# A change to a kernel

A Trainium2 kernel in raw Bass. Each change is traced through the code before it is run; then its result is given, and at the end why.

## The inputs

From the reference program:

~~~python
D_MODEL = 1024
BATCH = 1
SEQ = 256
DEPTH = 1
GRID_W = 64
CTX_LEN = 256
HEAD_DIM = 64
A_HEADS = 8
A_KV_HEADS = 2
A_GROUP = A_HEADS // A_KV_HEADS
A_WIDTH = A_HEADS * HEAD_DIM
B_HEADS = 4
B_V_DIM = 2 * HEAD_DIM
B_WIDTH = B_HEADS * B_V_DIM
N_BRANCH = 2
A_Q_COLS = A_HEADS * HEAD_DIM
A_KV_COLS = A_KV_HEADS * HEAD_DIM
B_QK_COLS = B_HEADS * 2 * HEAD_DIM
IN_SPLIT = [A_Q_COLS, A_KV_COLS, A_KV_COLS, B_QK_COLS, B_QK_COLS, B_WIDTH, D_MODEL, D_MODEL]
IN_COLS = sum(IN_SPLIT)
IN_OFFSETS = [int(v) for v in np.cumsum(IN_SPLIT)[:-1]]
ROPE_THETA = 10000.0
AXIS_PAIRS = HEAD_DIM // 4
Q_BLOCK = 128
N_EXPERTS = 32
TOP_K = 4
D_EXPERT = D_MODEL
SWIGLU_LIMIT = 7.0
SWIGLU_ALPHA = 1.702
MOE_BLOCK = 128
N_MOD = 6
EPS = 1e-6
SUBLN_EPS = 1e-5
DEPTH_2 = 2
N_MIXERS = 4
F32 = jnp.float32
OUT_SCALE = 0.5
A_HEADS_2 = 4
A_DQK = 128
A_DV = 256
A_CHUNK = 64
A_IN = 2 * A_HEADS_2 * A_DQK + 2 * A_HEADS_2 * A_DV + 2 * A_HEADS_2
B_HEADS_2 = 8
B_DH = 128
B_BLOCK = 256
def setup_inputs(seed=0):
    out = dict(first_inputs(seed))
    for name, value in second_inputs(seed + 1).items():
        if name != "x":
            out[name + "_2"] = value
    return out
def setup_inputs(seed=0):
    import zlib
    import numpy as np
    out = dict(_drawn_inputs(seed))
    spreads = {}
    factors = {'norm_attn': 4.703,
     'q_norm_a': 8.0,
     'k_norm_a': 8.0,
     'q_norm_b': 7.121,
     'k_norm_b': 7.069,
     'lambda_q1': 4.512,
     'lambda_q2': 8.0,
     'lambda_k2': 4.711,
     'subln_b': 4.081,
     'router_b': 4.101,
     'b_gate': 8.0,
     'b_up': 8.0,
     'b_down': 8.0,
     'norm_mix_2': 4.642,
     'norm_ffn_2': 5.021,
     'a_g_out_2': 8.0,
     'b_g_q_2': 8.0,
     'b_g_k_2': 8.0}
    for name, (base, spread) in spreads.items():
        noise = np.random.default_rng([zlib.crc32(name.encode()), seed]).standard_normal(out[name].shape)
        drawn = base * np.exp(spread * noise) if base else spread * noise
        out[name] = jnp.asarray(drawn.astype(out[name].dtype))
    for name, factor in factors.items():
        out[name] = (out[name] * factor).astype(out[name].dtype)
    return out
~~~

## The kernel

This version passes the check below. Parts that the changes do not touch are left out, as marked.

~~~python
from contextlib import ExitStack
import math
import numpy as np
import concourse.bass as bass
import concourse.mybir as mybir
F32 = mybir.dt.float32
I32 = mybir.dt.int32
ALU = mybir.AluOpType
ACT = mybir.ActivationFunctionType
AX = mybir.AxisListType.X
T = 256
D = 1024
KT = 8
NE = 32
EPS = 1e-6
NEG = -1e30
LAM_INIT = 0.8 - 0.6 * math.exp(0.0)
DFF = 2816
FK = DFF // 128
SLOT = 4096
NSLOT = 6
ARENA = 21504
PCOL = {}
_at = 0
for _name, _n in (("norm_attn", 8), ("qna", 1), ("kna", 1), ("qnb", 1), ("knb", 1), ("subln", 1),
                  ("norm_mlp", 8), ("c2", 16), ("b_ada", 96), ("b_gate", 256), ("b_up", 256),
                  ("norm_mix", 16), ("norm_ffn", 16), ("a_g_out", 8), ("gq", 1), ("gk", 1),
                  ("lam", 4), ("bi", 1), ("bf", 1)):
    PCOL[_name] = _at
    _at += _n
NP = _at
CCOL = {}
_at = 0
for _name, _n in (("ident", 128), ("ones", 128), ("blk", 128), ("r1", 128), ("r2", 128), ("swp", 128),
                  ("cos1", 256), ("sin1", 256), ("mask0", 256), ("mask1", 256), ("inv", 1)):
    CCOL[_name] = _at
    _at += _n
NCC = _at
def shape_constants():
    c = np.zeros((128, NCC), np.float32)
    def put(name, a):
        c[:, CCOL[name]:CCOL[name] + a.shape[1]] = a
    i = np.arange(128)
    put("ident", np.eye(128, dtype=np.float32))
    put("ones", np.ones((128, 128), np.float32))
    put("blk", (i[:, None] // 64 == i[None, :] // 64).astype(np.float32))
    r = np.zeros((128, 128), np.float32)
    r[i[1::2], i[0::2]] = -1.0
# ... lines 49 to 56 left out
    inv = (1.0 / (np.float32(10000.0) ** (np.arange(16, dtype=np.float32) / np.float32(16)))).astype(np.float32)
    ang = np.concatenate([(n // 64).astype(np.float32)[:, None] * inv,
                          (n % 64).astype(np.float32)[:, None] * inv], axis=1)
    pair = (i % 64) // 2
    put("cos1", np.cos(ang.astype(np.float64)).astype(np.float32).T[pair])
    put("sin1", np.sin(ang.astype(np.float64)).astype(np.float32).T[pair])
    for q in range(2):
        put(f"mask{q}", np.where(n[None, :] <= i[:, None] + 128 * q, 0.0, NEG).astype(np.float32))
    iv = np.zeros(128, np.float32)
    half = (np.float32(500000.0) ** (-np.arange(16, dtype=np.float32) * np.float32(2.0 / 32))).astype(np.float32)
    iv[0:16] = half
    iv[16:32] = half
    put("inv", iv[:, None])
    return c
class Queue:
    def __init__(self, sem):
        self.sem, self.n, self.items, self.met = sem, 0, [], {}
    def _waits(self, needs):
        top = {}
        def walk(x):
            if x is None:
                return
            if isinstance(x, list):
                for y in x:
                    walk(y)
                return
            k = id(x[0])
            if x[1] > self.met.get(k, 0) and x[1] > top.get(k, (None, 0))[1]:
                top[k] = x
        for x in needs:
            walk(x)
        for k, x in top.items():
            self.met[k] = x[1]
        return list(top.values())
    def __call__(self, fn, *needs):
        self.n += 1
        self.items.append((self._waits(needs), fn, self.sem, 1))
        return (self.sem, self.n)
    def dma(self, fn, sem, count, *needs):
        self.items.append((self._waits(needs), fn, sem, 16))
        return (sem, count)
    def last(self):
        return (self.sem, self.n)
    def wait(self, *needs):
        self.items.append((self._waits(needs), None, None, 0))
    def replay(self, eng):
        for waits, fn, sem, inc in self.items:
            for s, v in waits:
                eng.wait_ge(s, v)
            if fn is not None:
                fn(eng).then_inc(sem, inc)
class Ring:
    def __init__(self, aps):
        self.aps, self.free = aps, [(k, []) for k in range(len(aps))]
    def take(self):
        assert self.free, "no buffer of the ring is free"
        k, readers = self.free.pop(0)
        return k, self.aps[k], readers
    def give(self, k, *readers):
        self.free.append((k, list(readers)))
def pipeline(gens, width):
    gens, active = list(gens), []
# ... lines 119 to 129 left out
def build(nc, A, stage=99):
    with ExitStack() as ctx:
        def sb(name, shape, dt=F32):
            return ctx.enter_context(nc.sbuf_tensor(name, shape, dt))
        def sem(name):
            return ctx.enter_context(nc.semaphore(name))
        pe, dve, act, pool, sp = (Queue(sem(f"s_{n}")) for n in ("pe", "dve", "act", "pool", "sp"))
        con = sb("con", [128, NCC])
        par = sb("par", [128, NP])
        xT = sb("xT", [128, KT, T])
        bdn = sb("bdn", [NE, D])
        rw = sb("rw", [128, KT, NE])
        rb = sb("rb", [128, NE])
        wgt = sb("wgt", [128, KT, 8])
        pos = sb("pos", [128, T], I32)
        small = sb("small", [128, 512])
        arena = sb("arena", [128, ARENA])
        ringt = sb("ring", [128, NSLOT, SLOT])
        PS = [ctx.enter_context(nc.psum_tensor(f"ps{i}", [128, 512], F32)) for i in range(8)]
        s_ld = sem("s_ld")
        s_slot = [sem(f"s_slot{i}") for i in range(NSLOT)]
        s_out = sem("s_out")
        def C(name, w=128, p=128):
            return con[0:p, CCOL[name]:CCOL[name] + w]
        def P(name, j=0, w=1, p=128):
            return par[0:p, PCOL[name] + j:PCOL[name] + j + w]
        nld = [0]
        def load(dst, src):
            nld[0] += 16
            act.dma(lambda e: e.dma_start(dst, src), s_ld, nld[0])
        at = [0]
        def alloc(cols, p=128):
            a = arena[0:p, at[0]:at[0] + cols]
            at[0] += cols
            assert at[0] <= ARENA, at[0]
            return a
        def alloc3(k, n, p=128):
            return alloc(k * n, p).rearrange("p (k n) -> p k n", k=k)
        smat = [0]
        def tiny(cols, p=128):
            a = small[0:p, smat[0]:smat[0] + cols]
            smat[0] += cols
            assert smat[0] <= 512, smat[0]
            return a
        def phase():
            ends = [pe.last(), dve.last(), act.last(), pool.last()]
            for q in (pe, dve, act, pool):
                q.wait(ends)
            at[0] = 0
            smat[0] = 0
        ctxT = alloc3(KT, T)
        load(con[:, :], A["con"])
        load(par[:, :], A["par"])
        load(xT[:, :, :], A["xT"].rearrange("(k p) n -> p k n", p=128))
        load(ctxT[:, :, :], A["ctxT"].rearrange("(k p) n -> p k n", p=128))
        load(bdn[:, :], A["b_down"][0])
        load(rw[:, :, :], A["router_w"][0].rearrange("(k p) n -> p k n", p=128))
        load(rb[:, :], A["router_b"].partition_broadcast(128) if False else A["router_b"].broadcast_to([128, NE]))
        load(wgt[:, :, :], A["a_w_in"][0].rearrange("(k p) n -> p k n", p=128)[:, :, 3072:3080])
        load(pos[:, :], A["positions"].broadcast_to([128, T]))
        ld = (s_ld, nld[0])
        slot_n = [0] * NSLOT
        slots = Ring([ringt[:, i, :] for i in range(NSLOT)])
        class Slot:
            def __init__(self, src, k, n):
                self.k, ap, free = slots.take()
                self.ap = ap[:, 0:k * n].rearrange("p (k n) -> p k n", k=k)
                slot_n[self.k] += 16
                dst = self.ap
                self.tok = sp.dma(lambda e: e.dma_start(dst, src), s_slot[self.k], slot_n[self.k], free)
            def done(self, *toks):
                slots.give(self.k, *toks)
        def wcols(w, c0, n=512, k0=0, k=8):
            return Slot(w.rearrange("(k p) n -> p k n", p=128)[:, k0:k0 + k, c0:c0 + n], k, n)
        bank = Ring([p[:, :] for p in PS])
        def mms(out, pairs, *needs):
            pairs = list(pairs)
            def go(e):
                for i, (l, r) in enumerate(pairs):
                    m = e.matmul(out, l, r, start=i == 0, stop=i == len(pairs) - 1, skip_group_check=True)
                return m
            return pe(go, *needs)
        def tt(q, out, a, b, op, *needs):
            return q(lambda e: e.tensor_tensor(out, a, b, op), *needs)
        def ts(q, out, a, s1, s2, op0, op1, *needs):
            if op1 is None:
                return q(lambda e: e.tensor_scalar(out, a, s1, None, op0), *needs)
            return q(lambda e: e.tensor_scalar(out, a, s1, s2, op0, op1), *needs)
        def stt(out, a, s, b, op0, op1, *needs, acc=None):
            if acc is None:
                return dve(lambda e: e.scalar_tensor_tensor(out, a, s, b, op0, op1), *needs)
            return dve(lambda e: e.scalar_tensor_tensor(out, a, s, b, op0, op1, accum_out=acc), *needs)
        def af(out, a, func, *needs, **kw):
            return act(lambda e: e.activation(out, a, func, **kw), *needs)
        def inv_rms(out, ss_ps, ss_tok, n, eps, free):
            a = ts(dve, out, ss_ps, 1.0 / n, eps, ALU.mult, ALU.add, ss_tok, free)
            b = af(out, out, ACT.Sqrt, a)
            c = dve(lambda e: e.reciprocal(out, out), b)
            return c, a
        def norm_full(src, src_tok, rs, sqb, free):
            s = af(sqb[:, :, :], src, ACT.Square, src_tok, free)
            b, ps, fr = bank.take()
            m = mms(ps[:, 0:T], [(C("ones"), sqb[:, k, :]) for k in range(KT)], s, ld, fr)
            t, used = inv_rms(rs, ps[:, 0:T], m, D, EPS, free)
            bank.give(b, used)
            return t
        hx = alloc3(KT, T)
        hc = ctxT
        sq = alloc3(KT, T)
# ... lines 239 to 243 left out
        def ada():
            for s in range(12):
                w = wcols(A["w_ada"][0], 512 * s)
                b, ps, fr = bank.take()
                for j in range(4):
                    m = mms(ps[:, 2 * j:2 * j + 2], [(w.ap[:, k, 128 * j:128 * j + 128], c2[:, k, :]) for k in range(KT)],
                            w.tok, t_silu, fr)
                w.done(m)
                t = tt(dve, mod[:, 8 * s:8 * s + 8], ps[:, 0:8], P("b_ada", 8 * s, 8), ALU.add, m, ld)
                bank.give(b, t)
                mod_tok.append(t)
        ada()
        def M(part, k, who=0):
            j = 2 * (8 * part + k) + who
            return mod[:, j:j + 1]
# ... lines 259 to 261 left out
        for who in range(2):
            g = ga1.rearrange("p (t k) -> p t k", t=2)[:, who, :]
            t_g = stt(g, m3[:, 1, :, who], 1.0, P("norm_attn", 0, 8), ALU.add, ALU.mult, mod_tok[-1], ld)
        def modulated(src, dst, rs, t_rs, gcol, shcol, t_g, scr):
            for k in range(KT):
                n, buf, fr = scr.take()
                a = stt(buf[:, 0:T], src[:, k, :], gcol(k), rs, ALU.mult, ALU.mult, t_rs, t_g, fr)
                b = af(dst[:, k, :], buf[:, 0:T], ACT.Identity, a, bias=shcol(k))
                scr.give(n, b)
            return b
        scrA = [alloc(512) for _ in range(6)]
        scr = Ring(scrA)
# ... lines 274 to 282 left out
        b, ps, fr = bank.take()
# ... lines 284 to 288 left out
        t_lam = ts(dve, nlam, lam, -LAM_INIT, None, ALU.add, None, t)
        def head_norm(ps, tok, b, n, gcol, blk, div, dst, rot=None, needs=None):
            ks, s, fs = scr.take()
            kq, q, fq = scr.take()
# ... lines 293 to 327 left out
        T_ = {}
        def run(gen, key):
            for t in gen:
                if t is not None:
                    T_[key] = t
                yield
        def qk_chunk(w, col, rhs, t_rhs, gcol, dst, rot, key, last=False):
            b, ps, fr = bank.take()
            m = mms(ps[:, 0:T], [(w.ap[:, k, col:col + 128], rhs[:, k, :]) for k in range(KT)], w.tok, t_rhs, fr)
            if last:
                w.done(m)
            yield
            yield from run(head_norm(ps, m, b, T, gcol, C("blk"), 64, dst, rot), key)
        W_in = A["w_in"][0]
        w0 = wcols(W_in, 0)
        w1 = wcols(W_in, 512)
        def v_tok(w, c0, n, rhs_tiles, dst, key, done=None):
            for j, (h, tk, q) in enumerate(rhs_tiles):
                b, ps, fr = bank.take()
                m = mms(ps[:, 0:n], [(h[:, k, 128 * q:128 * q + 128], w.ap[:, k, c0:c0 + n]) for k in range(KT)], w.tok, tk, fr)
                T_[key, j] = af(dst(j), ps[:, 0:n], ACT.Copy, m)
                bank.give(b, T_[key, j])
            return m
# ... lines 351 to 358 left out
        b, ps, fr = bank.take()
# ... lines 360 to 367 left out
        for c in range(4):
            w, col = (w2, 256 + 128 * c) if c < 2 else (w3, 128 * (c - 2))
            gens.append(qk_chunk(w, col, hx, t_hx, P("knb"), kb[:, c, 0:T], rot1, ("kb", c, 0)))
            gens.append(qk_chunk(w, col, hc, t_hc, P("knb"), kb[:, c, T:2 * T], None, ("kb", c, 1), c == 1))
        pipeline(gens, 2)
        m = v_tok(w3, 256, 256, four, lambda j: vb[:, j, 0:256], "vb0")
        w3.done(m)
        m = v_tok(w4, 0, 256, four, lambda j: vb[:, j, 256:512], "vb1")
        m_w4 = m
        yaT = alloc3(4, T)
        ybT = alloc3(4, T)
        PT = Ring([alloc3(4, T), alloc3(4, T)])
        smcol = sb("smcol", [128, 256])
        smn = [0]
        def smc():
            smn[0] = (smn[0] + 1) % 64
            return smcol[:, 4 * smn[0]:4 * smn[0] + 4]
        def softmax(qap, kap, n, scale, tq, mask=None):
            b, ps, fr = bank.take()
            m = mms(ps[:, 0:n], [(qap, kap)], tq, fr)
# ... lines 388 to 402 left out
            yield (kp, p, st, t)
        def turn(p, tp, n, pt, qt, ftok):
            b, ps, fr = bank.take()
            def go(e):
                for j in range(n // 128):
                    mm = e.transpose(ps[:, 128 * j:128 * j + 128], p[:, 128 * j:128 * j + 128], C("ident"))
                return mm
            m = pe(go, tp, fr, ld)
            src = ps[:, 0:n].rearrange("p (j q) -> p j q", q=128)
            t = af(pt[:, 0:n // 128, 128 * qt:128 * qt + 128], src, ACT.Copy, m, ftok)
            bank.give(b, t)
            return m, t
        def last_of(gen):
            r = None
            for r in gen:
                if r is None:
                    yield
            return r
# ... lines 421 to 498 left out
        for half in range(2):
# ... lines 500 to 515 left out
            wb.done(m2)
        def project_out(w_, K, src, t_src, gate, split=8):
            for half in range(2):
                ws = [wcols(w_, 512 * half, 512, k0, min(8, K - k0)) for k0 in range(0, K, 8)]
                for j in range(4):
                    c = 4 * half + j
                    b, ps, fr = bank.take()
                    prs = [(ws[k // 8].ap[:, k % 8, 128 * j:128 * j + 128], src[:, k, :]) for k in range(K)]
                    m = mms(ps[:, 0:T], prs, [w.tok for w in ws], t_src, fr)
                    if gate is None:
                        t = tt(dve, xT[:, c, :], ps[:, 0:T], xT[:, c, :], ALU.add, m)
                    else:
                        t = stt(xT[:, c, :], ps[:, 0:T], gate(c), xT[:, c, :], ALU.mult, ALU.add, m)
                    bank.give(b, t)
                for w in ws:
                    w.done(m)
            return t
        t_x = project_out(A["w_out"][0], KT, mg, t3, lambda c: M(2, c))
        def moe(t_x):
            phase()
            h2 = alloc3(KT, T)
            sq = alloc3(KT, T)
            acts = Ring([alloc3(KT, T), alloc3(KT, T)])
            scr = Ring([alloc(512) for _ in range(4)])
            rs = alloc(T)
            wT = alloc(T, NE)
            gm1 = tiny(8)
            t_g = stt(gm1, m3[:, 4, :, 0], 1.0, P("norm_mlp", 0, 8), ALU.add, ALU.mult)
            t_rs = norm_full(xT[:, :, :], t_x, rs, sq, None)
            t_h = modulated(xT, h2, rs, t_rs, lambda k: gm1[:, k:k + 1], lambda k: M(3, k), t_g, scr)
            tw = []
            for q in range(2):
                b, ps, fr = bank.take()
                m = mms(ps[:, 0:NE], [(h2[:, k, 128 * q:128 * q + 128], rw[:, k, :]) for k in range(KT)], t_h, fr)
                L, E_, G, Q, R_ = (tiny(NE) for _ in range(5))
                m8, s = tiny(8), tiny(4)
                t = tt(dve, L, ps[:, 0:NE], rb[:, :], ALU.add, m)
                bank.give(b, t)
                t = dve(lambda e, m8=m8, L=L: e.max(m8, L), t)
                t0 = ts(dve, s[:, 0:1], m8[:, 0:1], -1.0, None, ALU.mult, None, t)
                te = af(E_, L, ACT.Exp, t0, bias=s[:, 0:1])
                t1 = dve(lambda e, G=G, L=L, m8=m8, s=s: e.tensor_scalar(
                    G, L, m8[:, 3:4], 0.0, ALU.is_gt, ALU.add, accum_out=s[:, 1:2]), t)
                t2 = ts(dve, Q, L, m8[:, 3:4], None, ALU.is_equal, None, t)
                t3 = dve(lambda e, R_=R_, Q=Q: e.tensor_tensor_scan(R_, Q, Q, 0.0, ALU.add, ALU.bypass), t2)
                t4 = ts(dve, R_, R_, s[:, 1:2], 4.0, ALU.add, ALU.is_le, t3, t1)
                t5 = tt(dve, Q, Q, R_, ALU.mult, t4)
                t6 = tt(dve, G, G, Q, ALU.add, t5)
                t7 = stt(G, G, 1.0, E_, ALU.mult, ALU.mult, t6, te, acc=s[:, 2:3])
                t8 = dve(lambda e, s=s: e.reciprocal(s[:, 3:4], s[:, 2:3]), t7)
                t9 = ts(dve, G, G, s[:, 3:4], None, ALU.mult, None, t8)
                b, ps, fr = bank.take()
                m = pe(lambda e, ps=ps, G=G: e.transpose(ps[0:NE, 0:128], G, C("ident")), t9, fr)
                t = af(wT[:, 128 * q:128 * q + 128], ps[0:NE, 0:128], ACT.Copy, m)
                bank.give(b, t)
                tw.append(t)
            assert len(bank.free) == 8
            phase_y = [r for _, r in bank.free]
            banks = Ring([PS[i][:, :] for i in range(4)])
            banks.free = [(k, r) for k, r in bank.free if k < 4]
            Y = [PS[4 + c // 2][:, T * (c % 2):T * (c % 2) + T] for c in range(8)]
            for c in range(8):
                mY = pe(lambda e, c=c: e.matmul(Y[c], bdn[:, 128 * c:128 * c + 128], wT, start=c % 2 == 0, stop=False,
                                                skip_group_check=True), phase_y, tw)
            Wg, Wu, Wd = A["w_gate"][0], A["w_up"][0], A["w_down"][0]
            wb = Ring([alloc(T), alloc(T)])
            for ex in range(NE):
                ka, ac, fa = acts.take()
                kb_, bt, fb = banks.take()
                m = mms(bt[:, 0:T], [(C("ident")[0:NE, ex:ex + 1].to_broadcast([NE, 128]), wT)], tw, fb)
                kw, wbt, fw = wb.take()
                t_wb = af(wbt, bt[:, 0:T], ACT.Copy, m, fw)
                banks.give(kb_, t_wb)
                toks = []
                for half in range(2):
                    wg = wcols(Wg[ex], 512 * half)
                    wu = wcols(Wu[ex], 512 * half)
                    for j in range(4):
                        f = 4 * half + j
                        kp, ps, fr = banks.take()
                        m1 = mms(ps[:, 0:T], [(wg.ap[:, k, 128 * j:128 * j + 128], h2[:, k, :]) for k in range(KT)],
                                 wg.tok, fr)
                        m2 = mms(ps[:, T:2 * T], [(wu.ap[:, k, 128 * j:128 * j + 128], h2[:, k, :]) for k in range(KT)],
                                 wu.tok)
                        ks, s, fs = scr.take()
                        g, u = s[:, 0:T], s[:, T:2 * T]
                        t1 = ts(dve, g, ps[:, 0:T], P("b_gate", 8 * ex + f), 7.0, ALU.add, ALU.min, m2, fs)
                        t2 = ts(dve, u, ps[:, T:2 * T], P("b_up", 8 * ex + f), 7.0, ALU.add, ALU.min, m2, fs)
                        banks.give(kp, t1, t2)
                        t3 = af(ac[:, f, :], g, ACT.Sigmoid, t1, fa, scale=1.702)
                        t4 = ts(dve, u, u, -7.0, 1.0, ALU.max, ALU.add, t2)
                        t5 = tt(dve, u, u, wbt, ALU.mult, t4, t_wb)
                        t6 = tt(dve, g, g, u, ALU.mult, t5, t3)
                        t7 = tt(dve, ac[:, f, :], ac[:, f, :], g, ALU.mult, t6, t3)
                        scr.give(ks, t7)
                        toks.append(t7)
                    wg.done(m1)
                    wu.done(m2)
                wb.give(kw, toks[-1])
                for half in range(2):
                    wd = wcols(Wd[ex], 0, 1024, 4 * half, 4)
                    for j in range(4):
                        f = 4 * half + j
                        def go(e, wd=wd, j=j, f=f, ac=ac, last=ex == NE - 1 and f == 7):
                            for c in range(8):
                                m = e.matmul(Y[c], wd.ap[:, j, 128 * c:128 * c + 128], ac[:, f, :], start=False,
                                             stop=last, skip_group_check=True)
                            return m
                        m = pe(go, wd.tok, toks[f], mY)
                    wd.done(m)
                acts.give(ka, m)
            for c in range(8):
                t = stt(xT[:, c, :], Y[c], M(5, c), xT[:, c, :], ALU.mult, ALU.add, m)
            bank.free = banks.free + [(k, [t]) for k in range(4, 8)]
            return t
        if stage >= 2:
            t_x = moe(t_x)
        def normed(t_x, gname, layer):
            u = alloc3(KT, T)
            sq = alloc3(KT, T)
            rs = alloc(T)
            t_rs = norm_full(xT[:, :, :], t_x, rs, sq, None)
            for k in range(KT):
                t = stt(u[:, k, :], xT[:, k, :], P(gname, 8 * layer + k), rs, ALU.mult, ALU.mult, t_rs)
            return u, t, sq
        def ffn(t_x, layer):
            phase()
            u, t_u, sq = normed(t_x, "norm_ffn", layer)
            g = alloc3(FK, T)
            W = A["ffn_w_in"][layer]
# ... lines 646 to 660 left out
        def mlstm(t_x):
# ... lines 662 to 671 left out
            W = A["a_w_in"][0]
# ... lines 673 to 780 left out
        def moba(t_x):
# ... lines 782 to 790 left out
            PT = Ring([alloc3(2, T), alloc3(2, T)])
# ... lines 792 to 794 left out
            MAGIC = 12582912.0
# ... lines 796 to 809 left out
            W = A["b_w_in"][0]
            def chunk(w, col, gcol, dst, key, last):
                b, ps, fr = bank.take()
                m = mms(ps[:, 0:T], [(w.ap[:, k, col:col + 128], u[:, k, :]) for k in range(KT)], w.tok, t_u, fr)
                if last:
                    w.done(m)
                yield
                yield from run(head_norm(ps, m, b, T, gcol, C("ones"), 128, dst, rot2), key)
# ... lines 818 to 862 left out
        end = sp.dma(lambda e: e.dma_start(A["out"].rearrange("(k p) n -> p k n", p=128), xT[:, :, :]), s_out, 16, t_x)
        sp.wait(end)
        block = ctx.enter_context(nc.Block())
        block.sync(sp.replay)
# ... lines 867 to 870 left out
STAGE = 99
_DIRECT = ["b_down", "router_w", "router_b", "w_ada", "w_in", "w_oa", "w_ob", "w_out", "w_gate", "w_up", "w_down"]
_SECOND = {"a_w_in": "a_w_in_2", "a_w_out": "a_w_out_2", "b_w_in": "b_w_in_2", "b_w_out": "b_w_out_2",
           "ffn_w_in": "ffn_w_in_2", "ffn_w_out": "ffn_w_out_2", "positions": "positions_2"}
def kernel(**inputs):
# ... lines 876 to 879 left out
    I = {k: _np.asarray(v) for k, v in inputs.items()}
    par = _np.zeros((128, NP), _np.float32)
    def put(name, a):
        par[0:a.shape[0], PCOL[name]:PCOL[name] + a.shape[1]] = a
    def cols(v):
        return _np.ascontiguousarray(v.reshape(-1, 128).T)
    def twice(v):
        return _np.concatenate([v, v])[:, None]
# ... lines 888 to 910 left out
    for n, src in _SECOND.items():
        arrays[n] = _np.ascontiguousarray(I[src])
    nc = _bacc.Bacc("TRN2", target_bir_lowering=False, num_devices=1)
    A = {n: nc.dram_tensor(f"in_{n}", a.shape, _mybir.dt.from_np(a.dtype), kind="ExternalInput").ap()
         for n, a in arrays.items()}
    A["out"] = nc.dram_tensor("out_0", (D, T), F32, kind="ExternalOutput").ap()
# ... lines 917 to 920 left out
~~~

## The check

Each version is built for the chip and then run in the instruction-level simulator with its race detector on. The run must end, and the outputs must be finite and agree with the reference within bounds. A version can fail by a data race, a semaphore race, a deadlock, NaN or inf, wrong values, a read of memory that it has not written, or a refusal by the build. The simulator fills memory that was never written with NaN and refuses most reads of bytes that still belong to an earlier tile. The race detector takes semaphore waits and drains, with what follows from them, as order. Queue order serves between TensorE's matmuls and transposes, except in the row-tile case below; on another engine it does not order a compute instruction's write after an earlier compute instruction's read, whatever the distance. It also counts as data races, when nothing orders them, two engines on one PSUM bank and 32-partition quadrant, reads included; two matmuls from different row tiles of one tiling mode into one bank and quadrant; and two Pool instructions in which different Q7 cores both read or both write the same 16 partitions, the cores being counted from each operand's start partition. A wait on an engine's compute instruction covers its earlier compute instructions. Most reads of SBUF or PSUM bytes last written under another tensor's name are refused, padding included.

## Change 1, to the kernel above

~~~diff
--- before.py
+++ after.py
@@ -19,7 +19,9 @@
 FK = DFF // 128
 SLOT = 4096
 NSLOT = 6
-ARENA = 21504
+CAP = 96
+LIMIT = CAP
+ARENA = 21248
 PCOL = {}
 _at = 0
 for _name, _n in (("norm_attn", 8), ("qna", 1), ("kna", 1), ("qnb", 1), ("knb", 1), ("subln", 1),
@@ -32,7 +34,7 @@
 CCOL = {}
 _at = 0
 for _name, _n in (("ident", 128), ("ones", 128), ("blk", 128), ("r1", 128), ("r2", 128), ("swp", 128),
-                  ("cos1", 256), ("sin1", 256), ("mask0", 256), ("mask1", 256), ("inv", 1)):
+                  ("cos1", 256), ("sin1", 256), ("mask0", 256), ("mask1", 256), ("inv", 1), ("iota", 128)):
     CCOL[_name] = _at
     _at += _n
 NCC = _at
@@ -67,6 +69,7 @@
     iv[0:16] = half
     iv[16:32] = half
     put("inv", iv[:, None])
+    put("iota", np.tile(np.arange(128, dtype=np.float32), (128, 1)))
     return c
 class Queue:
     def __init__(self, sem):
@@ -100,10 +103,21 @@
     def wait(self, *needs):
         self.items.append((self._waits(needs), None, None, 0))
     def replay(self, eng):
-        for waits, fn, sem, inc in self.items:
+        self.play(eng, self.items)
+    def play(self, eng, items):
+        for waits, fn, sem, inc in items:
             for s, v in waits:
                 eng.wait_ge(s, v)
-            if fn is not None:
+            if sem == "fork":
+                flag, within, beyond = fn
+                count = eng.value_load(flag, min_val=0, max_val=T)
+                with eng.If(count <= inc):
+                    self.play(eng, within)
+                with eng.Else():
+                    self.play(eng, beyond)
+            elif sem == "pad":
+                eng.sem_inc(self.sem, inc)
+            elif fn is not None:
                 fn(eng).then_inc(sem, inc)
 class Ring:
     def __init__(self, aps):
@@ -142,7 +156,7 @@
         rb = sb("rb", [128, NE])
         wgt = sb("wgt", [128, KT, 8])
         pos = sb("pos", [128, T], I32)
-        small = sb("small", [128, 512])
+        small = sb("small", [128, 640])
         arena = sb("arena", [128, ARENA])
         ringt = sb("ring", [128, NSLOT, SLOT])
         PS = [ctx.enter_context(nc.psum_tensor(f"ps{i}", [128, 512], F32)) for i in range(8)]
@@ -169,7 +183,7 @@
         def tiny(cols, p=128):
             a = small[0:p, smat[0]:smat[0] + cols]
             smat[0] += cols
-            assert smat[0] <= 512, smat[0]
+            assert smat[0] <= 640, smat[0]
             return a
         def phase():
             ends = [pe.last(), dve.last(), act.last(), pool.last()]
@@ -191,7 +205,8 @@
         slot_n = [0] * NSLOT
         slots = Ring([ringt[:, i, :] for i in range(NSLOT)])
         class Slot:
-            def __init__(self, src, k, n):
+            def __init__(self, key, src, k, n):
+                self.key = key
                 self.k, ap, free = slots.take()
                 self.ap = ap[:, 0:k * n].rearrange("p (k n) -> p k n", k=k)
                 slot_n[self.k] += 16
@@ -199,8 +214,44 @@
                 self.tok = sp.dma(lambda e: e.dma_start(dst, src), s_slot[self.k], slot_n[self.k], free)
             def done(self, *toks):
                 slots.give(self.k, *toks)
-        def wcols(w, c0, n=512, k0=0, k=8):
-            return Slot(w.rearrange("(k p) n -> p k n", p=128)[:, k0:k0 + k, c0:c0 + n], k, n)
+        early = []
+        def wcols(w, c0, n=512, k0=0, k=8, ahead=False):
+            key = (w.tensor.name, w.offset, c0, n, k0, k)
+            if early and not ahead:
+                assert early[0].key == key, (early[0].key, key)
+                return early.pop(0)
+            slot = Slot(key, w.rearrange("(k p) n -> p k n", p=128)[:, k0:k0 + k, c0:c0 + n], k, n)
+            if ahead:
+                early.append(slot)
+            return slot
+        queues = [pe, dve, act, pool, sp]
+        def fork(flag, t_flag, limit, within, beyond, extra):
+            base = [(q.n, dict(q.met)) for q in queues]
+            state = (list(bank.free), list(slots.free), list(slot_n), list(early), list(extra.free))
+            ends, bodies, left = [], [], []
+            kept = [q.items for q in queues]
+            for body in (within, beyond):
+                bank.free, slots.free, slot_n[:], early[:], extra.free = (list(x) for x in state)
+                for q, (n, met) in zip(queues, base):
+                    q.n, q.met, q.items = n, dict(met), []
+                body()
+                ends.append([q.n for q in queues])
+                bodies.append([q.items for q in queues])
+                left.append(([k for k, _ in slots.free], list(slot_n), [(x.k, x.key) for x in early]))
+            assert left[0] == left[1]
+            for i, q in enumerate(queues):
+                q.n = max(e[i] for e in ends)
+                for e, items in zip(ends, bodies):
+                    if e[i] < q.n:
+                        items[i].append(([(q.sem, e[i])], None, "pad", q.n - e[i]))
+                q.items, q.met = kept[i], dict(base[i][1])
+                if bodies[0][i] or bodies[1][i]:
+                    q.wait(t_flag)
+                    q.items.append(([], (flag, bodies[0][i], bodies[1][i]), "fork", limit))
+            end = [q.last() for q in (pe, dve, act)]
+            bank.free = [(k, end) for k in range(8)]
+            slots.free = [(k, end) for k, _ in slots.free]
+            return end
         bank = Ring([p[:, :] for p in PS])
         def mms(out, pairs, *needs):
             pairs = list(pairs)
@@ -376,7 +427,7 @@
         m_w4 = m
         yaT = alloc3(4, T)
         ybT = alloc3(4, T)
-        PT = Ring([alloc3(4, T), alloc3(4, T)])
+        PT = Ring([alloc3(4, T), sq[:, 0:4, :]])
         smcol = sb("smcol", [128, 256])
         smn = [0]
         def smc():
@@ -531,11 +582,10 @@
                     w.done(m)
             return t
         t_x = project_out(A["w_out"][0], KT, mg, t3, lambda c: M(2, c))
-        def moe(t_x):
+        def moe(t_x, following):
             phase()
             h2 = alloc3(KT, T)
             sq = alloc3(KT, T)
-            acts = Ring([alloc3(KT, T), alloc3(KT, T)])
             scr = Ring([alloc(512) for _ in range(4)])
             rs = alloc(T)
             wT = alloc(T, NE)
@@ -543,7 +593,8 @@
             t_g = stt(gm1, m3[:, 4, :, 0], 1.0, P("norm_mlp", 0, 8), ALU.add, ALU.mult)
             t_rs = norm_full(xT[:, :, :], t_x, rs, sq, None)
             t_h = modulated(xT, h2, rs, t_rs, lambda k: gm1[:, k:k + 1], lambda k: M(3, k), t_g, scr)
-            tw = []
+            tw, tm, Gs = [], [], []
+            mT = alloc(T, NE)
             for q in range(2):
                 b, ps, fr = bank.take()
                 m = mms(ps[:, 0:NE], [(h2[:, k, 128 * q:128 * q + 128], rw[:, k, :]) for k in range(KT)], t_h, fr)
@@ -561,75 +612,236 @@
                 t4 = ts(dve, R_, R_, s[:, 1:2], 4.0, ALU.add, ALU.is_le, t3, t1)
                 t5 = tt(dve, Q, Q, R_, ALU.mult, t4)
                 t6 = tt(dve, G, G, Q, ALU.add, t5)
-                t7 = stt(G, G, 1.0, E_, ALU.mult, ALU.mult, t6, te, acc=s[:, 2:3])
+                Wt = E_
+                t7 = stt(Wt, G, 1.0, E_, ALU.mult, ALU.mult, t6, te, acc=s[:, 2:3])
                 t8 = dve(lambda e, s=s: e.reciprocal(s[:, 3:4], s[:, 2:3]), t7)
-                t9 = ts(dve, G, G, s[:, 3:4], None, ALU.mult, None, t8)
+                t9 = ts(dve, Wt, Wt, s[:, 3:4], None, ALU.mult, None, t8)
                 b, ps, fr = bank.take()
-                m = pe(lambda e, ps=ps, G=G: e.transpose(ps[0:NE, 0:128], G, C("ident")), t9, fr)
-                t = af(wT[:, 128 * q:128 * q + 128], ps[0:NE, 0:128], ACT.Copy, m)
-                bank.give(b, t)
-                tw.append(t)
+                m = pe(lambda e, ps=ps, G=G: e.transpose(ps[0:NE, 0:128], G, C("ident")), t6, fr)
+                m = pe(lambda e, ps=ps, Wt=Wt: e.transpose(ps[0:NE, 128:256], Wt, C("ident")), t9)
+                ta = af(mT[:, 128 * q:128 * q + 128], ps[0:NE, 0:128], ACT.Copy, m)
+                tb = af(wT[:, 128 * q:128 * q + 128], ps[0:NE, 128:256], ACT.Copy, m)
+                bank.give(b, tb)
+                tm.append(ta)
+                tw.append(tb)
+                Gs.append((Wt, t9))
+            cnt, posT = alloc(T, NE), alloc(T, NE)
+            most = alloc(NE, 1)
+            flag = alloc(4, 1).bitcast(I32)[:, 0:1]
+            posK = tiny(64).rearrange("p (q e) -> p q e", q=2)
+            t_cnt = dve(lambda e: e.tensor_tensor_scan(cnt, mT, mT, 0.0, ALU.add, ALU.bypass), tm)
+            t = tt(dve, posT, cnt, mT, ALU.mult, t_cnt)
+            t = ts(dve, posT, posT, -1.0, None, ALU.add, None, t)
+            b, ps, fr = bank.take()
+            for q in range(2):
+                m = pe(lambda e, ps=ps, q=q: e.transpose(ps[:, NE * q:NE * q + NE], posT[:, 128 * q:128 * q + 128],
+                                                         C("ident", NE, NE)), t, fr)
+            m2 = pe(lambda e, ps=ps: e.transpose(ps[0:1, 128:128 + NE], cnt[:, T - 1:T], C("ident", NE, NE)), t_cnt)
+            t_pos = af(posK, ps[:, 0:64].rearrange("p (q e) -> p q e", q=2), ACT.Copy, m)
+            t = dve(lambda e, ps=ps: e.tensor_reduce(most[:, 0:1], ps[0:1, 128:128 + NE], AX, ALU.max), m2)
+            bank.give(b, t, t_pos)
+            t_flag = dve(lambda e: e.tensor_copy(flag, most[:, 0:1]), t)
+            Wg, Wu, Wd = A["w_gate"][0], A["w_up"][0], A["w_down"][0]
+            for ahead in (True,):
+                for half in range(2):
+                    for W in (Wg, Wu):
+                        wcols(W[0], 512 * half, ahead=True)
+                for half in range(2):
+                    wcols(Wd[0], 512 * half, ahead=True)
             assert len(bank.free) == 8
-            phase_y = [r for _, r in bank.free]
-            banks = Ring([PS[i][:, :] for i in range(4)])
-            banks.free = [(k, r) for k, r in bank.free if k < 4]
+            before = [r for _, r in bank.free]
             Y = [PS[4 + c // 2][:, T * (c % 2):T * (c % 2) + T] for c in range(8)]
             for c in range(8):
                 mY = pe(lambda e, c=c: e.matmul(Y[c], bdn[:, 128 * c:128 * c + 128], wT, start=c % 2 == 0, stop=False,
-                                                skip_group_check=True), phase_y, tw)
-            Wg, Wu, Wd = A["w_gate"][0], A["w_up"][0], A["w_down"][0]
-            wb = Ring([alloc(T), alloc(T)])
-            for ex in range(NE):
-                ka, ac, fa = acts.take()
-                kb_, bt, fb = banks.take()
-                m = mms(bt[:, 0:T], [(C("ident")[0:NE, ex:ex + 1].to_broadcast([NE, 128]), wT)], tw, fb)
-                kw, wbt, fw = wb.take()
-                t_wb = af(wbt, bt[:, 0:T], ACT.Copy, m, fw)
-                banks.give(kb_, t_wb)
-                toks = []
-                for half in range(2):
-                    wg = wcols(Wg[ex], 512 * half)
-                    wu = wcols(Wu[ex], 512 * half)
-                    for j in range(4):
-                        f = 4 * half + j
-                        kp, ps, fr = banks.take()
-                        m1 = mms(ps[:, 0:T], [(wg.ap[:, k, 128 * j:128 * j + 128], h2[:, k, :]) for k in range(KT)],
-                                 wg.tok, fr)
-                        m2 = mms(ps[:, T:2 * T], [(wu.ap[:, k, 128 * j:128 * j + 128], h2[:, k, :]) for k in range(KT)],
-                                 wu.tok)
-                        ks, s, fs = scr.take()
-                        g, u = s[:, 0:T], s[:, T:2 * T]
-                        t1 = ts(dve, g, ps[:, 0:T], P("b_gate", 8 * ex + f), 7.0, ALU.add, ALU.min, m2, fs)
-                        t2 = ts(dve, u, ps[:, T:2 * T], P("b_up", 8 * ex + f), 7.0, ALU.add, ALU.min, m2, fs)
-                        banks.give(kp, t1, t2)
-                        t3 = af(ac[:, f, :], g, ACT.Sigmoid, t1, fa, scale=1.702)
-                        t4 = ts(dve, u, u, -7.0, 1.0, ALU.max, ALU.add, t2)
-                        t5 = tt(dve, u, u, wbt, ALU.mult, t4, t_wb)
-                        t6 = tt(dve, g, g, u, ALU.mult, t5, t3)
-                        t7 = tt(dve, ac[:, f, :], ac[:, f, :], g, ALU.mult, t6, t3)
-                        scr.give(ks, t7)
-                        toks.append(t7)
-                    wg.done(m1)
-                    wu.done(m2)
-                wb.give(kw, toks[-1])
-                for half in range(2):
-                    wd = wcols(Wd[ex], 0, 1024, 4 * half, 4)
-                    for j in range(4):
-                        f = 4 * half + j
-                        def go(e, wd=wd, j=j, f=f, ac=ac, last=ex == NE - 1 and f == 7):
+                                                skip_group_check=True), before, tw)
+            free4 = [(k, r) for k, r in bank.free if k < 4]
+            bank.free = free4
+            htok = sq.rearrange("p k n -> p (k n)").rearrange("p (q n) -> p q n", q=2)
+            for q in range(2):
+                for g in range(2):
+                    b, ps, fr = bank.take()
+                    def go(e, ps=ps, q=q, g=g):
+                        for j in range(4):
+                            m = e.transpose(ps[:, 128 * j:128 * j + 128],
+                                            h2[:, 4 * g + j, 128 * q:128 * q + 128], C("ident"))
+                        return m
+                    m = pe(go, t_h, fr)
+                    t_tok = af(htok[:, q, 512 * g:512 * g + 512], ps, ACT.Copy, m)
+                    bank.give(b, t_tok)
+            mark = at[0]
+            def finish(m):
+                for c in range(8):
+                    stt(xT[:, c, :], Y[c], M(5, c), xT[:, c, :], ALU.mult, ALU.add, m)
+                for args in following:
+                    wcols(*args, ahead=True)
+            def swiglu(out, ps, gsl, usl, ex, f, m, s, fs, scale_by, free):
+                n = gsl.stop - gsl.start
+                g, u = s[:, 0:n], s[:, T:T + n]
+                t1 = ts(dve, g, ps[:, gsl], P("b_gate", 8 * ex + f), 7.0, ALU.add, ALU.min, m, fs)
+                t2 = ts(dve, u, ps[:, usl], P("b_up", 8 * ex + f), 7.0, ALU.add, ALU.min, m, fs)
+                t3 = af(out, g, ACT.Sigmoid, t1, free, scale=1.702)
+                t4 = ts(dve, u, u, -7.0, 1.0, ALU.max, ALU.add, t2)
+                if scale_by is not None:
+                    t4 = tt(dve, u, u, scale_by[0], ALU.mult, t4, scale_by[1])
+                t5 = tt(dve, g, g, u, ALU.mult, t4, t3)
+                return tt(dve, out, out, g, ALU.mult, t5), t2
+            def routed():
+                at[0] = mark
+                xgs = Ring([alloc3(KT, CAP) for _ in range(2)])
+                acts = Ring([alloc3(KT, CAP) for _ in range(2)])
+                ygs = Ring([alloc(D, CAP) for _ in range(2)])
+                PwTs = Ring([alloc(T, CAP) for _ in range(2)])
+                Ss = Ring([alloc(4 * CAP).rearrange("p (a q s) -> p a q s", a=2, q=2) for _ in range(2)])
+                yts = Ring([alloc(CAP) for _ in range(4)])
+                def gather(ex):
+                    kS_, S, fS = Ss.take()
+                    kx, xg, fx = xgs.take()
+                    kp, PwT, fp = PwTs.take()
+                    for q in range(2):
+                        t1 = ts(dve, S[:, 0, q, :], C("iota", CAP), posK[:, q, ex:ex + 1], None, ALU.is_equal, None,
+                                t_pos, fS)
+                        t2 = ts(dve, S[:, 1, q, :], C("iota", CAP), posK[:, q, ex:ex + 1], Gs[q][0][:, ex:ex + 1],
+                                ALU.is_equal, ALU.mult, t_pos, fS)
+                    for g in range(2):
+                        b, ps, fr = bank.take()
+                        def go(e, ps=ps, g=g):
+                            for j in range(4):
+                                for q in range(2):
+                                    c = 512 * g + 128 * j
+                                    m = e.matmul(ps[:, CAP * j:CAP * j + CAP], htok[:, q, c:c + 128], S[:, 0, q, :],
+                                                 start=q == 0, stop=q == 1, skip_group_check=True)
+                            return m
+                        m = pe(go, t1, t_tok, fr)
+                        t = af(xg[:, 4 * g:4 * g + 4, :], ps[:, 0:4 * CAP].rearrange("p (j s) -> p j s", j=4),
+                               ACT.Copy, m, fx)
+                        bank.give(b, t)
+                    b, ps, fr = bank.take()
+                    def go(e, ps=ps):
+                        for q in range(2):
+                            m = e.transpose(ps[0:CAP, 128 * q:128 * q + 128], S[:, 1, q, :], C("ident"))
+                        return m
+                    m = pe(go, t2, fr)
+                    tp = af(PwT, ps[0:CAP, 0:T], ACT.Copy, m, fp)
+                    bank.give(b, tp)
+                    Ss.give(kS_, m)
+                    return kx, xg, t, kp, PwT, tp
+                nxt = gather(0)
+                owed = None
+                for ex in range(NE):
+                    kx, xg, t_xg, kp, PwT, t_pw = nxt
+                    ka, ac, fa = acts.take()
+                    toks = []
+                    for half in range(2):
+                        wg = wcols(Wg[ex], 512 * half)
+                        wu = wcols(Wu[ex], 512 * half)
+                        for j in range(4):
+                            f = 4 * half + j
+                            b, ps, fr = bank.take()
+                            m1 = mms(ps[:, 0:CAP], [(wg.ap[:, k, 128 * j:128 * j + 128], xg[:, k, :]) for k in range(KT)],
+                                     wg.tok, t_xg, fr)
+                            m2 = mms(ps[:, CAP:2 * CAP],
+                                     [(wu.ap[:, k, 128 * j:128 * j + 128], xg[:, k, :]) for k in range(KT)], wu.tok)
+                            ks, s, fs = scr.take()
+                            t, used = swiglu(ac[:, f, :], ps, slice(0, CAP), slice(CAP, 2 * CAP), ex, f, m2, s, fs, None, fa)
+                            bank.give(b, used)
+                            scr.give(ks, t)
+                            toks.append(t)
+                            if f == 1 and owed is not None:
+                                owed()
+                                owed = None
+                        wg.done(m1)
+                        wu.done(m2)
+                    xgs.give(kx, m2)
+                    if ex + 1 < NE:
+                        nxt = gather(ex + 1)
+                    ky, yg, fy = ygs.take()
+                    t_yg = []
+                    turned = []
+                    def turn_back(j, yt, kyt, t, b2, ps2, fr2, yg=yg, fy=fy, t_yg=t_yg):
+                        m = pe(lambda e: e.transpose(ps2[0:CAP, 128 * (j % 4):128 * (j % 4) + 128], yt, C("ident")), t, fr2)
+                        yts.give(kyt, m)
+                        if j % 4 == 3:
+                            c0 = 512 * (j // 4)
+                            t = dve(lambda e: e.tensor_copy(yg[:, c0:c0 + 512], ps2[0:CAP, :]), m, fy)
+                            bank.give(b2, t)
+                            t_yg.append(t)
+                    for half in range(2):
+                        wd = wcols(Wd[ex], 512 * half)
+                        b2, ps2, fr2 = bank.take()
+                        for j in range(4):
+                            c = 4 * half + j
+                            b, ps, fr = bank.take()
+                            m = mms(ps[:, 0:CAP], [(wd.ap[:, k, 128 * j:128 * j + 128], ac[:, k, :]) for k in range(KT)],
+                                    wd.tok, toks, fr)
+                            kyt, yt, fyt = yts.take()
+                            t = af(yt, ps[:, 0:CAP], ACT.Copy, m, fyt)
+                            bank.give(b, t)
+                            if turned:
+                                turn_back(*turned.pop())
+                            turned.append((c, yt, kyt, t, b2, ps2, fr2))
+                            if c == 7:
+                                turn_back(*turned.pop())
+                        wd.done(m)
+                    acts.give(ka, m)
+                    def put_back(ex=ex, yg=yg, ky=ky, PwT=PwT, kp=kp, t_yg=t_yg, t_pw=t_pw):
+                        def go(e):
                             for c in range(8):
-                                m = e.matmul(Y[c], wd.ap[:, j, 128 * c:128 * c + 128], ac[:, f, :], start=False,
-                                             stop=last, skip_group_check=True)
+                                m = e.matmul(Y[c], yg[:, 128 * c:128 * c + 128], PwT, start=False, stop=ex == NE - 1,
+                                             skip_group_check=True)
                             return m
-                        m = pe(go, wd.tok, toks[f], mY)
-                    wd.done(m)
-                acts.give(ka, m)
-            for c in range(8):
-                t = stt(xT[:, c, :], Y[c], M(5, c), xT[:, c, :], ALU.mult, ALU.add, m)
-            bank.free = banks.free + [(k, [t]) for k in range(4, 8)]
-            return t
+                        m = pe(go, t_yg, t_pw)
+                        ygs.give(ky, m)
+                        PwTs.give(kp, m)
+                        return m
+                    owed = put_back
+                finish(owed())
+            def dense():
+                at[0] = mark
+                acts = Ring([alloc3(KT, T)])
+                wb = Ring([alloc(T), alloc(T)])
+                for ex in range(NE):
+                    ka, ac, fa = acts.take()
+                    b, bt, fb = bank.take()
+                    m = mms(bt[:, 0:T], [(C("ident")[0:NE, ex:ex + 1].to_broadcast([NE, 128]), wT)], tw, fb)
+                    kw, wbt, fw = wb.take()
+                    t_wb = af(wbt, bt[:, 0:T], ACT.Copy, m, fw)
+                    bank.give(b, t_wb)
+                    toks = []
+                    for half in range(2):
+                        wg = wcols(Wg[ex], 512 * half)
+                        wu = wcols(Wu[ex], 512 * half)
+                        for j in range(4):
+                            f = 4 * half + j
+                            b, ps, fr = bank.take()
+                            m1 = mms(ps[:, 0:T], [(wg.ap[:, k, 128 * j:128 * j + 128], h2[:, k, :]) for k in range(KT)],
+                                     wg.tok, fr)
+                            m2 = mms(ps[:, T:2 * T], [(wu.ap[:, k, 128 * j:128 * j + 128], h2[:, k, :]) for k in range(KT)],
+                                     wu.tok)
+                            ks, s, fs = scr.take()
+                            t, used = swiglu(ac[:, f, :], ps, slice(0, T), slice(T, 2 * T), ex, f, m2, s, fs,
+                                             (wbt, t_wb), fa)
+                            bank.give(b, used)
+                            scr.give(ks, t)
+                            toks.append(t)
+                        wg.done(m1)
+                        wu.done(m2)
+                    wb.give(kw, t)
+                    for half in range(2):
+                        wd = wcols(Wd[ex], 512 * half)
+                        def go(e, wd=wd, half=half, ac=ac, last=ex == NE - 1):
+                            for j in range(4):
+                                for k in range(KT):
+                                    m = e.matmul(Y[4 * half + j], wd.ap[:, k, 128 * j:128 * j + 128], ac[:, k, :],
+                                                 start=False, stop=last and k == KT - 1, skip_group_check=True)
+                            return m
+                        m = pe(go, wd.tok, toks, mY)
+                        wd.done(m)
+                    acts.give(ka, m)
+                finish(m)
+            return fork(flag, t_flag, LIMIT, routed, dense, scr)
         if stage >= 2:
-            t_x = moe(t_x)
+            Wa = A["a_w_in"][0]
+            t_x = moe(t_x, [(Wa, 512 * i) for i in range(6)] if stage >= 3 else [])
         def normed(t_x, gname, layer):
             u = alloc3(KT, T)
             sq = alloc3(KT, T)
~~~

### Trace

1. The hunks in order.
- `CAP = 96`, `LIMIT`, `ARENA` 21504 to 21248 columns.
- `CCOL` and `shape_constants` gain `iota`, 128 columns in `con`.
- `Queue.replay` becomes `play`, with `fork` and `pad` items (register load, If/Else, `sem_inc`).
- `small` goes from 512 to 640 columns, and `tiny` asserts the same.
- `Slot` gets a key; `early` prefetch goes through `wcols(ahead=True)`; `fork` traces two bodies.
- The second buffer of the first `PT` becomes `sq[:, 0:4, :]`.
- `moe`: `mT`, `cnt`, `posT`, `most`, `flag`, `posK`, six early slots, `htok` in `sq`, bodies `routed` and `dense` on banks 0 to 3, with Y in banks 4 to 7.
- The call passes six `Wa` prefetches as `following`.

2. Space. `con` gains 128 fp32 columns, `small` gains 128 and `arena` loses 256, so the sum is unchanged. The moe arena before `mark` holds 2048 + 2048 + 2048 (`scr`) + 256 (`rs`) + 256 (`wT`) + 256 (`mT`) + 512 (`cnt`, `posT`) + 32 + 4 = 7460 columns. `routed` adds 1536 + 1536 + 2048 + 512 + 768 + 384 = 6784, giving 14244. `dense` adds 2048 + 512. `tiny` uses 8 + 2·172 + 64 = 416 of 640. All of it fits 21248.

3. `iota` bytes. They arrive with the `con` load under `s_ld`. DVE has already waited on `ld` at `P("b_ada", ...)` in `ada`, before any gather. Closed by that wait.

4. `play` and `fork`. Both bodies start from the same `q.n` and `met`. The shorter body gets `([(q.sem, e[i])], None, "pad", q.n - e[i])`, so its increment is issued only after all of that engine's counted instructions have landed. Could a wait inside a branch be met by the pad? Tokens within a branch are at most `e[i]`, and the pad starts there, so no. SP never raises its own `n`. Pool has no items in either body, hence no fork. `q.wait(t_flag)` precedes each load of `flag`, which DVE writes at `t_flag`. The order holds.

5. Slots. The six early slots are Wg 0, Wu 0, Wg 512, Wu 512, Wd 0, Wd 512 of expert 0. Both bodies ask in that order: `wg`, `wu` for each half, then `wd` twice. Release order is also the same, and six `following` loads end both bodies. So `assert left[0] == left[1]` holds, with equal `slot_n`. Whether `mlstm` asks for `Wa` in the prefetched order depends on lines left out.

6. `PT` over `sq`. `turn` writes it with ACT after the PE transpose `m`, and the PE semaphore covers PE's earlier reads of `sq` in `norm_full`. Any further use of `sq` would be in left-out lines.

7. Router transposes. The first goes to `ps[0:NE, 0:128]` after `t6`, the second to `ps[0:NE, 128:256]` after `t9`, and `m` is rebound to the second. Both `ta` and `tb` wait for that `m`, both are on ACT, and `bank.give(b, tb)` covers both. `Wt = E_` is rewritten by DVE after `te`, with `t8` and `t9` chained by waits. No other engine touches the bank meanwhile.

8. Position transposes. One bank is taken: `b, ps, fr = bank.take()`. With PE count N before it, the `q` loop issues PE N+1 into `ps[:, 0:32]` and N+2 into `ps[:, 32:64]`; `m` is N+2. Next, `m2 = pe(... e.transpose(ps[0:1, 128:128 + NE], cnt[:, T - 1:T], ...), t_cnt)` is N+3, on partition 0 of the same bank. Then:
`t_pos = af(posK, ps[:, 0:64]..., ACT.Copy, m)` waits for PE ≥ N+2 only, and reads all four quadrants of the bank.
`t = dve(lambda e: ... e.tensor_reduce(most[:, 0:1], ps[0:1, 128:128 + NE], AX, ALU.max), m2)` waits for PE ≥ N+3 and reads quadrant 0.

9. Is PE N+3 ordered against the ACT read? N+3 waits for `t_cnt`, which DVE finished before `posT` was even computed, so that wait is already met. Nothing makes N+3 wait for ACT, and ACT does not wait for N+3. Once N+2 completes, the ACT read and the PE write may run together in one bank, quadrant 0. The columns differ (0 to 63 against 128 to 159), but the Trainium skill's PSUM page states that disjoint columns of one bank and quadrant still collide, while only other quadrants or banks are safe.

10. Is the ACT read ordered against the DVE read? DVE waits for `m2` alone and `t_pos` for `m` alone. `bank.give(b, t, t_pos)` protects only the next taker of the bank. So a second unordered pair stands, ACT read against DVE read in quadrant 0. The check counts reads too, and the same skill page lists ScalarE-read with VectorE-read as a collision.

11. Could an earlier wait hide it? `_waits` drops only values already met, and `met` for ACT on PE cannot exceed N+2 here because N+3 is the newest instruction. This code lies before the fork, so it runs whatever the routing counts are.

12. Operands here. PE writes fp32 transposes to PSUM, DVE and ACT read it, and `flag` is an int32 view of `arena`, under the same tensor name. `most` gets its [1, 1] value from the reduce before `tensor_copy` reads it. Nothing illegal shows.

13. `gather`. Trip 0 takes `S`, `xg`, `PwT`. DVE writes `S[:, 0]` and `S[:, 1]`, and PE waits for the last `t1`, later the last `t2`. `Ss.give(kS_, m)` names the later PE instruction, which covers the selecting matmuls. Four blocks of 96 columns are 384 of 512 in a bank, with groups run one after another. ACT reads after all of them.

14. `turn_back` and banks. At half 1, j = 0, the old `b2`, the new `b2` and `b` are held, three of four. Four transposes fill `ps2` before the single DVE copy, so no reader overlaps them. Middle trip ex = 16: `owed` for 15 runs at f == 1, releasing `ygs` and `PwTs` before `gather(17)` takes one. At ex = 31 no gather follows, and `finish(owed())` waits for the last put-back. Each ring of two suffices.

15. `dense` and `htok`. ACT writes `htok` after PE transposes that follow PE's reads of `sq`. `dense` takes its only `acts` buffer with `fa` from the preceding matmul. `finish` waits for the final Y matmul. No fault here.

16. Weighing. The rest of the trace holds as far as its lines are printed. The fault is the count bank: a PE write and a DVE read in a bank and quadrant that ACT reads, with no wait between. It is present on every schedule as a missing order, and it comes ahead of the fork. The forecast is a data race by PSUM bank conflict at `t_pos` against `m2` or the reduce.

Verdict before the run: it fails with a data race (chance of passing: 6 in 100).

### Result

The version failed with a data race.

~~~text
PsumBankConflict: PSUM bank conflict (core 0): Activation READ(ps6) and the earlier PE WRITE(ps6) both use PSUM bank 6, partitions 0-31, and nothing orders them: the earlier instruction is PE instruction #1140 and engine Activation is only synchronized with PE instructions through #1139.
Prior Instruction I-12344 :  PE Matmult out=[dt.float32@ps6_set+128:[[512, 1], [1, 32]]] in=[dt.float32@con_set:[[1921, 32], [1, 32]], dt.float32@arena_set+7167:[[21248, 32], [1, 1]]] start_tensor_calc=True stop_tensor_calc=True is_transpose=True tile_size=(32, 32) tile_position=(0, 0)  update:S[s_pe]++1
Current Instruction I-1347 : ACT Activation wait:S[s_pe]>=234 out=[dt.float32@small_set+352:[[640, 128], [1, 64]]] in=[dt.float32@ps6_set:[[512, 128], [1, 64]], 0, 1, 0] func=ActivationFunctionType.Copy  update:S[s_act]++1
~~~

## Trying a fix

Steps 8 to 10 found it. PE #1140 is the `cnt` transpose at `ps6_set+128`; I-1347 is `t_pos`, synchronized only through #1139. `t_pos` must wait for `m2`, and the reduce for `t_pos`, closing step 10's read pair too.

~~~diff
--- before.py
+++ after.py
@@ -638,6 +638,6 @@
                                                          C("ident", NE, NE)), t, fr)
             m2 = pe(lambda e, ps=ps: e.transpose(ps[0:1, 128:128 + NE], cnt[:, T - 1:T], C("ident", NE, NE)), t_cnt)
-            t_pos = af(posK, ps[:, 0:64].rearrange("p (q e) -> p q e", q=2), ACT.Copy, m)
-            t = dve(lambda e, ps=ps: e.tensor_reduce(most[:, 0:1], ps[0:1, 128:128 + NE], AX, ALU.max), m2)
+            t_pos = af(posK, ps[:, 0:64].rearrange("p (q e) -> p q e", q=2), ACT.Copy, m2)
+            t = dve(lambda e, ps=ps: e.tensor_reduce(most[:, 0:1], ps[0:1, 128:128 + NE], AX, ALU.max), m2, t_pos)
             bank.give(b, t, t_pos)
             t_flag = dve(lambda e: e.tensor_copy(flag, most[:, 0:1]), t)
~~~

The ACT read now follows all three transposes, and the DVE read follows the ACT read, so no two engines share the bank unordered. Waits run PE to ACT to DVE, with no cycle; semaphore counts and space are unchanged. The remaining risk is a second fault behind the first, in the fork, its padding or the order of the prefetched slots against left-out lines. The printed bodies show none, so a pass is likelier than not. Chance of passing: 79 in 100.

The patched version passed the check.

The pass confirms both added waits together; no run tested either alone, and the patched version was not run on a chip. The patch cures the fault. It gives up the overlap of the ACT copy with the third transpose and with the DVE reduce, which the shared bank forbids. The try's "`t_pos` must wait for `m2`" is too strong: a separate bank for the count transpose would also do. The printed code shows no other bank with this fault.

## Why change 1 failed

The deciding rule comes from the check: two engines on one PSUM bank and 32-partition quadrant need an order, reads included. Before the change these lines did not exist, and in the router each bank had one reading engine, which waited for the last PE write. A chip is exposed too: where the accesses overlap in time, the Trainium skill's PSUM page gives `PSUM_COLLISION` and mostly wrong reads. Whether they overlap was not run.

The trace in hindsight. The trace's forecast was right; steps 8 to 10 decided it and hold. The printed addresses agree with step 2: `small_set+352` is 8 + 2·172, `arena_set+7167` is the last column of `cnt` (6912 + 255), and 1921 columns of `con` are 1793 + 128. Step 10's second pair is not named by the message; the patched version orders it with `t_pos`. Steps 5 and 6 left the `Wa` prefetch order and further uses of `sq` to left-out lines. The pass settles them for the simulator, as it does the fork, the slots and the rings on the branch that the check's inputs take; the other branch was traced and built, but not run.

To carry over. When a change lets two engines use one PSUM bank and 32-partition quadrant, check that waits order each access of one engine before or after each access of the other, two reads included, whatever the columns. Either order will do: a reader may wait for the later PE write, or that write may wait for the reader.
